# A change to a kernel

A Trainium2 kernel in raw Bass. Each change is traced through the code before it is run; then its result is given, and at the end why.

## The inputs

From the reference program:

~~~python
D_MODEL = 2048
BATCH = 1
SEQ = 256
DEPTH = 1
DEC_BATCH = 8
DEC_SEQ = 4
PAST_LEN = 2048
PAGE_SIZE = 128
MIX_WIDTH = D_MODEL
GLA_WIDTH = MIX_WIDTH // 2
GLA_HEADS = 4
GLA_DV = GLA_WIDTH // GLA_HEADS
GLA_DK = GLA_DV // 2
GLA_GATE_RANK = 16
GLA_TAU = 16.0
GLA_CHUNK = 16
MOBA_WIDTH = MIX_WIDTH - GLA_WIDTH
MOBA_HEADS = 8
MOBA_DH = MOBA_WIDTH // MOBA_HEADS
MOBA_BLOCK = 256
MOBA_TOPK = 3
MOBA_QBLOCK = 16
PEER_HEADS = 8
PEER_NKEYS = 128
PEER_EXPERTS = PEER_NKEYS * PEER_NKEYS
PEER_TOPK = 16
PEER_QDIM = 128
PEER_TOKEN_BLOCK = 128
PLE_DIM = 256
RMS_EPS = 1e-6
IN_WIDTHS = (GLA_HEADS * GLA_DK, GLA_HEADS * GLA_DK, GLA_WIDTH, GLA_WIDTH, GLA_GATE_RANK,
             MOBA_WIDTH, MOBA_WIDTH, MOBA_WIDTH)
IN_TOTAL = sum(IN_WIDTHS)
kernel_name = 'hymba_gla_moba_peer_decode_step'
_drawn_inputs = setup_inputs
def setup_inputs(seed: int = 0) -> dict:
    key = jax.random.key(seed)
    ks = jax.random.split(key, 24)
    n_pages = PAST_LEN // PAGE_SIZE
    n_used = DEC_BATCH * n_pages
    n_phys = n_used + (n_used + 3) // 4
    D = D_MODEL
    gla_k = GLA_HEADS * GLA_DK
    def nrm(k, shape, s=1.0):
        return s * jax.random.normal(k, shape, jnp.float32)
    return {
        'x_prompt': nrm(ks[0], (BATCH, SEQ, D)),
        'x_sample': nrm(ks[1], (DEC_BATCH, DEC_SEQ, D)),
        'cache_k': nrm(ks[2], (DEPTH, n_phys, PAGE_SIZE, MOBA_HEADS, MOBA_DH)),
        'cache_v': nrm(ks[3], (DEPTH, n_phys, PAGE_SIZE, MOBA_HEADS, MOBA_DH)),
        'state_gla': nrm(ks[4], (DEPTH, DEC_BATCH, GLA_HEADS, GLA_DK, GLA_DV)),
        'page_table': jax.random.permutation(ks[5], n_phys)[:n_used].reshape(DEC_BATCH, n_pages).astype(jnp.int32),
        'p_prompt': nrm(ks[6], (DEPTH, BATCH, SEQ, PLE_DIM)),
        'p_sample': nrm(ks[7], (DEPTH, DEC_BATCH, DEC_SEQ, PLE_DIM)),
        'g_mix': 1.0 + nrm(ks[8], (DEPTH, D), 0.1),
        'w_in': nrm(ks[9], (DEPTH, D, IN_TOTAL), D ** -0.5),
        'w_gate_up': nrm(ks[10], (DEPTH, GLA_GATE_RANK, gla_k), GLA_GATE_RANK ** -0.5),
        'b_gate': nrm(ks[11], (DEPTH, gla_k), 0.1),
        'g_gla_out': 1.0 + nrm(ks[12], (DEPTH, GLA_DV), 0.1),
        'w_out': nrm(ks[13], (DEPTH, MIX_WIDTH, D), MIX_WIDTH ** -0.5),
        'g_ffn': 1.0 + nrm(ks[14], (DEPTH, D), 0.1),
        'w_peer_q': nrm(ks[15], (DEPTH, D, PEER_HEADS * PEER_QDIM), D ** -0.5),
        'peer_sub_keys': nrm(ks[16], (DEPTH, PEER_HEADS, 2, PEER_NKEYS, PEER_QDIM // 2), (PEER_QDIM // 2) ** -0.5),
        'peer_u': nrm(ks[17], (DEPTH, PEER_EXPERTS, D), D ** -0.5),
        'peer_v': nrm(ks[18], (DEPTH, PEER_EXPERTS, D), PEER_HEADS ** -0.5),
        'w_ple_gate': nrm(ks[19], (DEPTH, D, D), D ** -0.5),
        'w_ple_proj': nrm(ks[20], (DEPTH, PLE_DIM, D), PLE_DIM ** -0.5),
        'g_final': 1.0 + nrm(ks[21], (D,), 0.1),
    }
def setup_inputs(seed=0):
    import zlib
    import numpy as np
    out = dict(_drawn_inputs(seed))
    spreads = {}
    factors = {}
    for name, (base, spread) in spreads.items():
        noise = np.random.default_rng([zlib.crc32(name.encode()), seed]).standard_normal(out[name].shape)
        drawn = base * np.exp(spread * noise) if base else spread * noise
        out[name] = __import__('jax').numpy.asarray(drawn.astype(out[name].dtype))
    for name, factor in factors.items():
        out[name] = (out[name] * factor).astype(out[name].dtype)
    return out
~~~

## The kernel

This version passes the check below. Parts that the changes do not touch are left out, as marked.

~~~python
from contextlib import ExitStack
import numpy as np
import concourse.bass as bass
from concourse import mybir
F32 = mybir.dt.float32
I32 = mybir.dt.int32
U32 = mybir.dt.uint32
ALU = mybir.AluOpType
ACT = mybir.ActivationFunctionType
AX = mybir.AxisListType
P = 128
D = 2048
KT = D // P
T = 256
DB, TQ = 8, 4
TS = DB * TQ
N = T + TS
# ... lines 18 to 20 left out
GH, GDK, GDV = 4, 128, 256
MH, DH = 8, 128
RANK = 16
# ... lines 24 to 31 left out
QG, KG, RG, VG, QM, KM, VM = 0, 4, 8, 16, 24, 32, 40
OT = VG
NIN = 48
# ... lines 35 to 38 left out
SLOTS = 4
# ... lines 40 to 52 left out
ZW = 32
class Link:
    def __init__(self, eng, sem):
        self.eng, self.sem, self.n, self.turn, self.per = eng, sem, 0, None, 0
    def count(self):
        return self.n if self.turn is None else self.turn * self.per + self.n
    def __call__(self, ins):
        self.n += 1
        ins.then_inc(self.sem, 1)
        self.eng.wait_ge(self.sem, self.count())
    def enter(self, turn, per):
        self.turn, self.per, self.first = turn, per, self.n
# ... lines 65 to 68 left out
def program(nc, A, O):
    ctx = ExitStack()
    with ctx:
        def sb(name, shape, dt=F32):
            return ctx.enter_context(nc.sbuf_tensor(name, shape, dt))
        def sem(name):
            return ctx.enter_context(nc.semaphore(name))
# ... lines 76 to 79 left out
        ident = sb("ident", [P, P])
# ... lines 81 to 83 left out
        states = sb("states", [P, 3, GH * GDV])
# ... lines 85 to 89 left out
        bgate = sb("bgate", [P, GH])
        pages = sb("pages", [1, DB * NPG], I32)
        small = sb("small", [P, 64])
        ebend = sb("ebend", [P, GH, DB])
        qe = sb("qe", [P, GH, TS])
        tokb = sb("tokb", [TS, DB])
        fold = sb("fold", [P, TS])
        proj = big[:, 0:NIN * N].rearrange("p (j n) -> p j n", n=N)
        vnat = big[:, NIN * N:NIN * N + 3 * D].rearrange("p (t c) -> p t c", c=D)
        kept = ([vnat[:, t, i * 512:(i + 1) * 512] for t in range(3) for i in range(2)] +
# ... lines 100 to 102 left out
        chunk = [r[:, i * GH * N:(i + 1) * GH * N].rearrange("p (h n) -> p h n", n=N)
                 for r in (flatx, flata) for i in range(4)]
        cumb, dist_e, eq, ek = chunk[0:4]
        late23 = wring[:, 2:SLOTS, :].rearrange("p s w -> p (s w)")
        qs, ks = (late23[:, i * GH * N:(i + 1) * GH * N].rearrange("p (h n) -> p h n", n=N) for i in range(2))
        osq = flatx[:, 0:8 * N].rearrange("p (j n) -> p j n", n=N)
        st = states[:, :, :].rearrange("p s c -> p (s c)")
        gatt, gatt_s, gatt_top = st[:, 0:1024], st[0:TS, 1024:1152], st[:, 1152:1664]
        gtmp, gtmp_s = st[:, 1664:2688], st[0:TS, 2688:2816]
        gsp = st[:, 1024:2048]
# ... lines 113 to 119 stand in the diff
        kpage = ([big[:, r * 1024:(r + 1) * 1024] for r in range(6)] + [states[:, r, :] for r in (1, 2)] +
                 [kflat[:, r * 1024:(r + 1) * 1024] for r in range(8)])
        vmflat = big[:, VM * N:VM * N + 2 * 1024]
# ... lines 123 to 129 stand in the diff
        late = flatx[:, GH * N:]
        sbias, sprobT, so = (late[:, a:b] for a, b in ((0, 512), (1024, 1536), (1536, 2560)))
        sown = late[0:TS, 2560:2560 + DB * TS].rearrange("p (b k) -> p b k", k=TS)
        sownp, sownT = late[0:TS, 2816:2848], late[0:TS, 2848:2880]
        rows = late[:, 2880:3072]
# ... lines 135 to 171 left out
        two = big[:, r0:r0 + 2 * P].rearrange("p (s k) -> p s k", k=P)
# ... lines 173 to 195 left out
        sq1 = proj[:, 0:KT, :]
# ... lines 197 to 206 left out
        home_of = {j: (again + homes[TRANSIENT:])[p] for p, j in enumerate(GATE_ORDER)}
# ... lines 208 to 219 left out
        raw = kflat[:, 0:KT * N].rearrange("p (k n) -> p k n", n=N)
        wz = kflat[:, KT * N:KT * N + KT * ZW].rearrange("p (k r) -> p k r", r=ZW)
        zT = st[:, 0:N]
        wgu = st[:, 512:1024]
        ps = ctx.enter_context(nc.psum_tensor("ps", [P, 8, 512], F32))
        epsc = small[:, 20:21]
        def sems(text):
            return [sem(n) for n in text.split()]
        subk_in = sem("subk_in")
        const_in, x_again, late_in, ple_in = sems("const_in x_again late_in ple_in")
        x_in = [sem(f"x_in{q}") for q in range(4)]
        sums_done, attn_in, gproj_free, gbank_free = sems("sums_done attn_in gproj_free gbank_free")
        gproj_in = [sem(f"gproj_in{j}") for j in range(2)]
        snat_out, snat_mm = sems("snat_out snat_mm")
        w_in = [sem(f"w_in{k}") for k in range(SLOTS)]
        w_slots_free = sem("w_slots_free")
        banks_free = sem("banks_free")
# ... lines 237 to 243 left out
        kend_in, kexp_out, kend_t, kend_out = sems("kend_in kexp_out kend_t kend_out")
        og_mm, og_out, gs_mm, gs_out = sems("og_mm og_out gs_mm gs_out")
        state_in = [sem(f"state_in{i}") for i in range(2)]
        state_out, states_gone, vb_done, state_mm, state_new = sems("state_out states_gone vb_done state_mm state_new")
# ... lines 248 to 250 left out
        k_in = [sem(f"k_in{i}") for i in range(4)]
        v_in = [sem(f"v_in{i}") for i in range(3)]
# ... lines 253 to 259 left out
        u_in = [sem(f"u_in{k}") for k in range(UR)]
        vt_in = [sem(f"vt_in{k}") for k in range(VR)]
        top_done, exp_done, late_idx, u_read, gelu_done, coef_done = sems("top_done exp_done late_idx u_read gelu_done coef_done")
        diag_set, pe_units, yn_out, yt_mm, yt_out = sems("diag_set pe_units yn_out yt_mm yt_out")
        sig_done, gate_done, el_done, sqr_done, ssq_mm, tile_mm = sems("sig_done gate_done el_done sqr_done ssq_mm tile_mm")
        pass_in = [sem(f"pass_in{k}") for k in range(3)]
        wple_in = ([(pass_in[p % 3], 16 * (p // 3 + 1)) for p in range(8)] +
                   [(w_in[k], (NMO + NOUT) // SLOTS * 16 + (64 if k < 2 else 0) + 16) for k in range(SLOTS)] +
                   [(x_in[k], 32) for k in range(4)])
        again_in = [sem(f"again_in{k}") for k in range(3)] + gproj_in
        again_at = [16] * 3 + [NGL // 2 * 16 + 16] * 2
        sq_summed = sem("sq_summed")
        sample_step = sem("sample_step")
        dve_own, act_own, stored, kv_stored, waits_over = sems("dve_own act_own stored kv_stored waits_over")
        HS_OUT, HST_MM, HST_OUT, GATES_MM, GATES_OUT, HS_NEW, HS_SQ, SS_MM, SS_OUT, YS_READY = range(1, 11)
        block = ctx.enter_context(nc.Block())
        TT = [(0, P), (P, P), (T, TS)]
        NG = NPG // 4
        vbank = (0, 1, 2, 3, 0, 1, 4, 5, 3, 0, 4, 5)
        gbank = [(3, 0)[n % 2] for n in range(NGL - LATE_TILES)] + [2] * LATE_TILES
        place = [n if n < 8 else VG + n - 8 if n < 16 else RG + n - 16 for n in range(NGL)]
# ... lines 281 to 294 left out
        def _(sp):
            consts = ((ident[:, :], A["ident"]), (masks[:, :, :], A["masks"]),
                      (gffn[:, :], A["g_ffn"]), (gfin[:, :], A["g_fin"]),
                      (ggla[:, :], A["g_gla"]), (bgate[:, :], A["b_gate"]), (pages[:, :], A["pages"]),
                      (wz, A["w_z"]), (wgu, A["w_gu"]), (tokb[:, :], A["tokb"]), (fold[:, :], A["fold"]))
# ... lines 300 to 373 left out
            sp.dma_start(ofrequest, A["ofrequest"]).then_inc(late_in, 16)
            sp.wait_ge(vt_out, 6)
            for t, (lo, n) in enumerate(TT):
                sp.dma_start(O["v_new"][lo:lo + n, :], vnat[0:n, t, 1024:2048]).then_inc(kv_stored, 16)
            sp.dma_start(O["k_new"], proj[:, KM:KM + MH, :]).then_inc(kv_stored, 16)
# ... lines 379 to 497 left out
        def _(act):
# ... lines 499 to 504 left out
            def copy_out(i, first, dst):
                for k in range(SLOTS):
                    act.wait_ge(w_slots_free, (i + first) * SLOTS + k + 1 + SLOTS)
                    act.activation(dst[:, bass.ds(i * SLOTS + k, 1), :].rearrange("p a n -> p (a n)"), ps[:, k, 0:N],
                                   ACT.Copy).then_inc(banks_free, 1)
            def value_out(m):
                t, q = (m % 6) // 2, m % 2
                lo, n = TT[t]
                act.wait_ge(vt_done, m + 1)
                act.activation(vnat[0:n, t, (2 * (m < 6) + q) * 512:(2 * (m < 6) + q + 1) * 512], ps[0:n, vbank[m], :], ACT.Copy).then_inc(vt_out, 1)
# ... lines 515 to 521 left out
            act.activation(zT, ps[:, 6, 0:N], ACT.Copy).then_inc(z_out, 1)
            act.wait_ge(const_in, 16 * NCONST)
            act.wait_ge(gate_mm, 1)
            for h in range(GH):
                act.activation(eq[:, h, :], ps[:, 4 + h, 0:N],
                               ACT.Identity, bias=bgate[:, h:h + 1]).then_inc(gate_out, 1)
            act.wait_ge(gate_out, GH)
# ... lines 529 to 532 left out
            with act.Fori(1, NMO // SLOTS) as i:
                copy_out(i, 0, proj[:, NIN - NMO:NIN, :])
            for m in range(6):
                value_out(m)
            def gla_out(n):
                act.wait_ge(gproj_free, n + 1)
                act.activation(proj[:, place[n], :], ps[:, gbank[n], 0:N], ACT.Copy).then_inc(gbank_free, 1)
# ... lines 540 to 543 left out
            def probabilities_out(b):
                act.wait_ge(pT_mm, b + 1)
                act.activation(sprobT, ps[:, 4, :], ACT.Copy).then_inc(pT_out, 1)
                act.activation(sownT, ps[0:TS, 5, 0:TS], ACT.Copy).then_inc(pT_out, 1)
# ... lines 548 to 557 left out
            act.activation(kendT, kendT, ACT.Exp).then_inc(kexp_out, 1)
            act.activation(qe[:, :, :], cumb[:, :, T:N], ACT.Exp).then_inc(kexp_out, 1)
            act.activation(ebend[:, :, :], cumb[:, :, T + TQ - 1:N:TQ], ACT.Exp).then_inc(kexp_out, 1)
# ... lines 561 to 567 left out
            def prompt_exps(h):
# ... lines 569 to 571 left out
                act.activation(pbias[s], pdist, ACT.Copy, scale=2.0 ** (-8.0 * (h + 1) / MH)).then_inc(pb_done, 1)
                act.wait_ge(pq_s, h + 1)
                for q, (lo, n) in enumerate(((0, P), (P, 2 * P))):
                    act.activation(pprob[s][:, lo:lo + n], pprob[s][:, lo:lo + n], ACT.Exp, bias=small[:, 4 * s + q:4 * s + q + 1],
                                   accum_out=small[:, 8 + 4 * s + q:9 + 4 * s + q]).then_inc(pe_done, 1)
            def prompt_copies(h):
                act.wait_ge(pt_mm, h + 1)
                act.activation(pprobT[h % 2], ps[:, 7, 0:384], ACT.Copy).then_inc(pt_out, 1)
                act.wait_ge(po_mm, h + 1)
                act.activation(proj[:, OT + 8 + h, 0:T], ps[:, 7, 0:T], ACT.Copy).then_inc(po_out, 1)
            act.wait_ge(late_in, 32)
# ... lines 583 to 591 stand in the diff
                if m >= MH - LATE_TILES:
                    gla_out(2 * MH + m)
            prompt_copies(MH - 1)
            act.wait_ge(gbank_free, 2 + NGL)
            act.activation(proj[:, RG:RG + 8, :], proj[:, RG:RG + 8, :], ACT.Silu).then_inc(silu_done, 1)
            for h in range(GH):
                act.wait_ge(og_out, 2 * h + 2)
                act.activation(osq[:, 2 * h:2 * h + 2, :], proj[:, OT + 2 * h:OT + 2 * h + 2, :], ACT.Square).then_inc(og_sq, 1)
            for h in range(GH):
                act.wait_ge(og_ssum, h + 1)
                act.activation(ek[:, h, :], ps[:, 6 + h % 2, 0:N], ACT.Sqrt, bias=epsc, scale=1.0 / GDV).then_inc(og_rt, 1)
            root(2)
            act.wait_ge(gs_mm, 1)
            own(act.activation(gsp[:, 0:512], ps[:, 4, :], ACT.Copy))
            act.activation(gsp[:, 512:1024], ps[:, 5, :], ACT.Copy).then_inc(gs_out, 1)
            def query_copied(h):
                act.wait_ge(query_mm, h + 1)
                act.activation(qpT[:, h, :], ps[:, h % 2, 0:N], ACT.Copy).then_inc(query_out, 1)
            def scores_copied(h):
                act.wait_ge(score_mm, h + 1)
                for hf in range(2):
                    act.activation(scores01[:, h, :, hf, :], ps[:, 2 + 2 * (h % 2) + hf, 0:2 * P].rearrange("p (t k) -> p t k", k=P),
                                   ACT.Copy).then_inc(score_out, 1)
            def turned(t):
                for q in range(4):
                    act.wait_ge(cn_mm, 4 * t + q + 1)
                    act.activation(cnat[:, t, q * 512:(q + 1) * 512], ps[:, 4 + q, :], ACT.Copy).then_inc(cn_out, 1)
# ... lines 619 to 642 left out
            for q in range(4):
                act.wait_ge(score_mm, PH + q + 1)
                act.activation(scores2[:, q // 2, 4 * (q % 2):4 * (q % 2) + 4].rearrange("p a k -> p (a k)"), ps[:, q, :], ACT.Copy).then_inc(score_out, 1)
            turned(2)
            def embedding_out(m):
                act.wait_ge(emb_mm, m + 1)
                if m < 4:
                    act.activation(cnat[:, 0, m * 512:(m + 1) * 512], ps[:, 1 + m % 3, :], ACT.Copy).then_inc(emb_out, 1)
                elif m == 4:
                    act.activation(embs, ps[:, 1 + m % 3, :], ACT.Copy).then_inc(emb_out, 1)
                else:
                    act.wait_ge(u_read, 2 * P)
                    act.activation(cnat[:, 1, (m - 5) * 512:(m - 4) * 512], ps[:, 1 + m % 3, :], ACT.Copy).then_inc(emb_out, 1)
            def diagonals(a, b):
                for j in range(a, b):
# ... lines 658 to 660 left out
                    token, n = (ident, P) if j < 2 * P else (fold, TS)
                    act.activation(diag[:, j % 4, 0:n], token[:, :], ACT.Copy, scale=coef[:, j:j + 1]).then_inc(diag_set, 1)
                    if j - 2 in EMB_AT[:-1]:
                        embedding_out(EMB_AT.index(j - 2))
            def natural_out(t):
                act.wait_ge(pe_units, (t + 1) * P)
                for c in range(4):
                    act.activation(ynat[t][:, c * 512:(c + 1) * 512], ps[:, 4 * t + c, :], ACT.Copy).then_inc(yn_out, 1)
# ... lines 669 to 706 left out
            act.activation(hs, ps[:, 0, :], ACT.Copy).then_inc(sample_step, 1)
            act.wait_ge(sample_step, HST_MM)
            act.activation(hsT, ps[:, 1, :], ACT.Copy).then_inc(sample_step, 1)
# ... lines 710 to 716 left out
        def _(pe):
# ... lines 718 to 745 left out
            for kt in range(KT):
                c = kt % 4
                mm = pe.matmul(ps[c * ZW:(c + 1) * ZW, 6, 0:N], wz[:, kt, :], aT[:, kt, :], start=(kt < 4), stop=(kt >= KT - 4),
                               tile_position=(0, c * ZW), skip_group_check=True)
# ... lines 750 to 773 left out
            pe.wait_ge(gate_out, GH)
# ... lines 775 to 779 left out
            def turn_value(m):
                t, q = (m % 6) // 2, m % 2
                lo, n = TT[t]
# ... lines 783 to 818 left out
            def turn(b):
# ... lines 820 to 823 left out
                pe.transpose(ps[0:TS, 5, 0:TS], sownp, ident[0:TS, 0:TS]).then_inc(pT_mm, 1)
# ... lines 825 to 839 left out
            def values(b, g):
# ... lines 841 to 845 left out
                for c in range(2):
                    for j in range(4):
                        mm = pe.matmul(ps[j * TS:(j + 1) * TS, 6 + c, :], sprobT[:, g * P + j * TS:g * P + (j + 1) * TS],
                                       vpage[4 * ((4 * b + g) % 3) + j][:, c * 512:(c + 1) * 512], start=(g == 0), stop=(g == NG - 1 and j != 2 + c),
                                       tile_position=(0, j * TS))
                mm.then_inc(v_free, 1)
                if g == NG - 1:
                    for c in range(2):
                        j = 2 + c
                        mm = pe.matmul(ps[j * TS:(j + 1) * TS, 6 + c, :], sownT, vnat[0:TS, 2, 1024 + c * 512:1024 + (c + 1) * 512],
                                       start=False, stop=True, tile_position=(0, j * TS))
                    mm.then_inc(pv_done, 1)
            def own_heads(b):
                pe.wait_ge(so_out, 2 * b + 2)
                for c in range(2):
                    mm = pe.matmul(ps[c * TS:(c + 1) * TS, 1, :], spread[:, 28 - b * TQ:60 - b * TQ], so[:, c * 512:(c + 1) * 512],
                                   start=(b == 0), stop=(b == DB - 1), tile_position=(0, c * TS), skip_group_check=True)
# ... lines 863 to 899 left out
            for h in range(MH):
                mm = pe.matmul(ps[:, 2, h * TS:(h + 1) * TS], onat[:, (h % 4) * DH:(h % 4 + 1) * DH], ident[0:2 * TS, (h // 4) * TS:(h // 4 + 1) * TS],
# ... lines 902 to 904 left out
            def level(m):
                pe.wait_ge(lev_in, m + 1)
                q_, k_ = (qs, ks) if m else (proj[:, QG:QG + 4, :], proj[:, KG:KG + 4, :])
                if m == len(LEVELS) + 1:
                    for h in range(GH):
                        mm = pe.matmul(ps[:, 0, h * P:(h + 1) * P], k_[:, h, 0:P], q_[:, h, P:T], start=True, stop=True)
                else:
                    for t in range(2):
                        for h in range(GH):
                            mm = pe.matmul(ps[:, t, h * P:(h + 1) * P], k_[:, h, t * P:(t + 1) * P],
                                           q_[:, h, t * P:(t + 1) * P], start=True, stop=True)
                if m <= 2:
                    for h in range(GH):
                        mm = pe.matmul(ps[0:TS, 2, h * TS:(h + 1) * TS], k_[:, h, T:N], q_[:, h, T:N], start=True, stop=True)
                mm.then_inc(lev_mm, 1)
            def request_state(b):
                pe.wait_ge(state_in[b % 2], (b // 2 + 1) * 16)
# ... lines 922 to 933 stand in the diff
                    pe.wait_ge(pq_s, h)
                pe.matmul(ps[:, 6, 0:P], proj[:, QM + h, 0:P], proj[:, KM + h, 0:P], start=True, stop=True)
                pe.matmul(ps[:, 6, P:3 * P], proj[:, QM + h, P:T], proj[:, KM + h, 0:T], start=True, stop=True).then_inc(pq_mm, 1)
            def prompt_values(h):
                s = h % 2
# ... lines 939 to 941 left out
                for c in range(3):
                    mm = pe.transpose(ps[:, 7, c * P:(c + 1) * P], pprob[s][:, c * P:(c + 1) * P], ident[:, :])
                mm.then_inc(pt_mm, 1)
                pe.wait_ge(pt_out, h + 1)
                v0, v1 = (vnat[:, t, 1024 + h * DH:1024 + (h + 1) * DH] for t in range(2))
                pe.matmul(ps[:, 7, 0:P], v0, pprobT[s][:, 0:P], start=True, stop=True)
                pe.matmul(ps[:, 7, P:T], v0, pprobT[s][:, P:2 * P], start=True, stop=False)
                pe.matmul(ps[:, 7, P:T], v1, pprobT[s][:, 2 * P:3 * P], start=False, stop=True).then_inc(po_mm, 1)
# ... lines 950 to 959 stand in the diff
                prompt_scores(m)
                if tile:
                    gla_tile(tile, 0)
                request_state(m)
# ... lines 964 to 970 left out
            for c in range(2):
                mm = pe.transpose(ps[:, 3, 256 + c * P:256 + (c + 1) * P], snat[:, c * P:(c + 1) * P], ident[:, :])
# ... lines 973 to 975 left out
            for j in range(8):
# ... lines 977 to 980 left out
                v0, v1, v2 = (vnat[0:n, t, h * GDV + c * P:h * GDV + (c + 1) * P] for t, (_, n) in enumerate(TT))
# ... lines 982 to 986 left out
            for h in range(GH):
# ... lines 988 to 993 left out
            def out_half(k, half):
                for kt in range(8 * half, 8 * half + 8):
                    if not half:
                        pe.wait_ge(og_done, kt + 1)
                    mm = pe.matmul(ps[:, k, 0:N], wring[:, k, kt * P:(kt + 1) * P], proj[:, OT + kt, :], start=(kt == 8), stop=(kt == 7))
# ... lines 999 to 1006 left out
            with pe.Fori(1, NOUT // SLOTS) as i:
                tiles(i, W_OUT, proj[:, OT:OT + KT, :])
            sum_squares(2)
            for h in range(GH):
                for t in range(2):
                    mm = pe.matmul(ps[:, 4 + h // 2, (h % 2) * GDV:(h % 2 + 1) * GDV], kend[:, t, h * P:(h + 1) * P],
                                   vnat[:, t, h * GDV:(h + 1) * GDV], start=(t == 0), stop=(t == 1))
# ... lines 1014 to 1045 left out
            def turn_normed(t):
                lo, n = TT[t]
# ... lines 1048 to 1166 left out
        def _(dve):
            own = Link(dve, dve_own)
            dve.memset(epsc, EPS).then_inc(eps_set, 1)
            def normalise(n, src, dst, gain, then):
                dve.wait_ge(roots, n)
                own(dve.reciprocal(rstd[:, :], rstd[:, :]))
                for kt in range(KT):
                    dve.scalar_tensor_tensor(out=dst[:, kt, :], in0=src[:, kt, :], scalar=gain[:, kt:kt + 1],
                                             in1=rstd[:, :], op0=ALU.mult, op1=ALU.mult).then_inc(then, 1)
# ... lines 1176 to 1179 left out
            for kt in range(KT):
                if kt % 4 == 0:
                    dve.wait_ge(x_in[kt // 4], 16)
                dve.tensor_scalar(raw[:, kt, :], xT[:, kt, :], gmix[:, kt:kt + 1], None, ALU.mult).then_inc(raw_set, 1)
# ... lines 1184 to 1190 left out
            for k in range(SLOTS):
                dve.wait_ge(w_slots_free, SLOTS + k + 1)
                dve.tensor_tensor(proj[:, NIN - NMO + k, :], ps[:, k, 0:N], rstd[:, :], ALU.mult).then_inc(banks_free, 1)
            dve.wait_ge(gate_out, GH)
# ... lines 1195 to 1212 left out
            def queries(b):
                dve.tensor_copy(qpad.rearrange("p (h x) -> p h x", x=TS + TQ)[:, :, 0:TQ],
                                proj[:, QM:QM + MH, bass.ds(T + b * TQ, TQ)]).then_inc(qp_done, 1)
            def keep_scores(b):
# ... lines 1217 to 1219 left out
                dve.scalar_tensor_tensor(out=kept[b], in0=bank, scalar=SCALE, in1=sbias, op0=ALU.mult, op1=ALU.add).then_inc(kept_in, 1)
            def attended(b):
# ... lines 1222 to 1225 left out
                for c in range(2):
                    dve.scalar_tensor_tensor(out=so[:, c * 512:(c + 1) * 512].rearrange("p (h k) -> p h k", k=DH),
                                             in0=ps[:, 6 + c, :].rearrange("p (h k) -> p h k", k=DH), scalar=small[:, 18:19],
                                             in1=ofhead[:, 4 * c:4 * c + 4].rearrange("p (h o) -> p h o", o=1).broadcast_to([P, 4, DH]),
                                             op0=ALU.mult, op1=ALU.mult).then_inc(so_out, 1)
            def softmax(b):
# ... lines 1232 to 1234 left out
                own(dve.scalar_tensor_tensor(out=sownp, in0=ps[0:TS, 5, 2 * TS:3 * TS], scalar=SCALE, in1=sown[:, b, :], op0=ALU.mult, op1=ALU.add))
# ... lines 1236 to 1246 left out
                for r in (1, 2):
                    own(dve.scalar_tensor_tensor(out=sel, in0=iot, scalar=idf[:, r:r + 1], in1=sel, op0=ALU.is_equal, op1=ALU.add))
                dve.tensor_scalar(sel, sel, -1.0, -NEG, ALU.add, ALU.mult).then_inc(sel_in, 1)
                dve.wait_ge(sel_mm, b + 1)
                s_ = kept[b].rearrange("q (g k) -> q g k", k=PAGE)
                own(dve.tensor_tensor(s_, s_, ps[:, 2, 0:NG].rearrange("q (g o) -> q g o", o=1).broadcast_to([P, NG, PAGE]), ALU.add))
# ... lines 1253 to 1255 left out
                dve.tensor_scalar(negmax, negmax, ownmax, -1.0, ALU.max, ALU.mult).then_inc(top_in, 1)
# ... lines 1257 to 1275 left out
            dve.tensor_copy(proj[:, OT + 8:OT + 16, T:N], ps[:, 2, 0:MH * TS].rearrange("p (h t) -> p h t", t=TS)).then_inc(sot_out, 1)
            for h in range(GH):
                dve.tensor_scalar(kendT[:, h, 0:T], cumb[:, h, 0:T], -1.0, cumb[:, h, T - 1:T], ALU.mult, ALU.add)
                b_ = cumb[:, h, T:N].rearrange("p (b x) -> p b x", x=TQ)
                ins = dve.tensor_tensor(kendT[:, h, T:N].rearrange("p (b x) -> p b x", x=TQ), b_[:, :, TQ - 1:TQ].broadcast_to([P, DB, TQ]), b_, ALU.subtract)
            ins.then_inc(kend_in, 1)
            dve.wait_ge(gbank_free, 2 + NGL - LATE_TILES)
            dve.tensor_scalar(proj[:, QG:QG + 4, :], proj[:, QG:QG + 4, :], float(GDK) ** -0.5, None, ALU.mult).then_inc(lev_in, 1)
            dve.wait_ge(lev_in, 1)
            def distances(m):
# ... lines 1286 to 1288 left out
                for h in range(GH):
# ... lines 1290 to 1292 left out
            def decayed(m):
                n = N if m < 2 else T
                dve.wait_ge(exps_out, m + 1)
                dve.tensor_tensor(qs[:, :, 0:n], proj[:, QG:QG + 4, 0:n], eq[:, :, 0:n], ALU.mult)
                dve.tensor_tensor(ks[:, :, 0:n], proj[:, KG:KG + 4, 0:n], ek[:, :, 0:n], ALU.mult).then_inc(lev_in, 1)
                dve.wait_ge(lev_in, m + 2)
            def add_level(m):
# ... lines 1300 to 1303 left out
                mask = ident if m == 0 else masks[:, m - 1, :]
# ... lines 1305 to 1308 left out
                for c, n, w, to, tmp in parts:
                    mk = mask[0:n, 0:w].rearrange("p (o t) -> p o t", o=1).broadcast_to([n, GH, w])
                    ins = dve.tensor_tensor(v(tmp if m else to, w), v(ps[0:n, c, 0:GH * w], w), mk, ALU.mult)
                own(ins)
                if m:
                    for c, n, w, to, tmp in parts:
                        ins = dve.tensor_tensor(to, to, tmp, ALU.add)
# ... lines 1316 to 1322 stand in the diff
            def request_state(b):
                dve.wait_ge(state_mm, b + 1)
# ... lines 1325 to 1331 stand in the diff
                dve.wait_ge(pb_done, h + 1)
                dve.wait_ge(pq_mm, h + 1)
                if h >= 2:
                    dve.wait_ge(pt_mm, h - 1)
                own(dve.scalar_tensor_tensor(out=pprob[s], in0=ps[:, 6, 0:384], scalar=SCALE, in1=pbias[s], op0=ALU.mult, op1=ALU.add))
                dve.tensor_reduce(small[:, 4 * s:4 * s + 1], pprob[s][:, 0:P], AX.X, ALU.max, negate=True)
                dve.tensor_reduce(small[:, 4 * s + 1:4 * s + 2], pprob[s][:, P:3 * P], AX.X, ALU.max, negate=True).then_inc(pq_s, 1)
            def prompt_probabilities(h):
# ... lines 1340 to 1342 left out
                dve.tensor_scalar(pprob[s][:, 0:P], pprob[s][:, 0:P], small[:, 8 + 4 * s:9 + 4 * s], None, ALU.mult)
                dve.tensor_scalar(pprob[s][:, P:3 * P], pprob[s][:, P:3 * P], small[:, 9 + 4 * s:10 + 4 * s], None, ALU.mult).then_inc(pp_done, 1)
            distances(0)
            dve.wait_ge(kexp_out, 3)
            dve.wait_ge(late_in, 32)
            own(dve.tensor_tensor(qe[:, :, :], qe[:, :, :], proj[:, QG:QG + 4, T:N], ALU.mult))
# ... lines 1349 to 1362 stand in the diff
            dve.tensor_copy(snat, ps[:, 3, 0:GDV]).then_inc(snat_out, 1)
            prompt_probabilities(MH - 1)
            add_level(len(LEVELS) + 1)
            dve.wait_ge(snat_mm, 1)
            for c in range(2):
                ins = dve.tensor_copy(proj[:, OT + c:OT + 8:2, T:N], ps[:, 3, 256 + c * P:256 + (c + 1) * P].rearrange("p (h t) -> p h t", t=TS))
            own(ins)
            for j in range(8):
                o_, b_ = proj[:, OT + j, :], ps[:, 4 + j % 2, 0:N]
# ... lines 1372 to 1375 left out
                dve.tensor_tensor(o_[:, T:N], o_[:, T:N], b_[:, T:N], ALU.add).then_inc(og_out, 1)
            dve.wait_ge(silu_done, 1)
            for h in range(GH):
                dve.wait_ge(og_rt, h + 1)
                own(dve.reciprocal(ek[:, h, :], ek[:, h, :]))
                for j in (2 * h, 2 * h + 1):
                    ins = dve.scalar_tensor_tensor(out=proj[:, OT + j, :], in0=proj[:, OT + j, :], scalar=ggla[:, j % 2:j % 2 + 1],
                                                   in1=ek[:, h, :], op0=ALU.mult, op1=ALU.mult)
                own(ins)
                for j in (2 * h, 2 * h + 1):
                    dve.tensor_tensor(proj[:, OT + j, :], proj[:, OT + j, :], proj[:, RG + j, :], ALU.mult).then_inc(og_done, 1)
# ... lines 1387 to 1391 left out
            with dve.Fori(0, NOUT // SLOTS) as i:
                own.enter(i, 2 * SLOTS)
                for k in range(SLOTS):
                    dve.wait_ge(w_slots_free, (i + W_OUT) * SLOTS + k + 1 + SLOTS)
                    x_ = xT[:, bass.ds(i * SLOTS + k, 1), :].rearrange("p a n -> p (a n)")
                    dve.tensor_tensor(x_, x_, ps[:, k, 0:N], ALU.add).then_inc(banks_free, 1)
# ... lines 1398 to 1402 left out
            def top16(lists, values, index):
                for r in range(2):
                    at = slice(8 * r, 8 * r + 8)
                    for l, x in enumerate(lists):
# ... lines 1407 to 1409 left out
                    for l, x in enumerate(lists):
# ... lines 1411 to 1413 left out
                    if r == 0:
                        for l, x in enumerate(lists):
# ... lines 1416 to 1424 left out
            def top_pairs(head):
                column = head * PK
                own(dve.tensor_tensor(cand.rearrange("p (i j) -> p i j", j=16),
                                      half[:, 0, :].rearrange("p (i o) -> p i o", o=1).broadcast_to([P, 16, 16]),
                                      half[:, 1, :].rearrange("p (o j) -> p o j", o=1).broadcast_to([P, 16, 16]), ALU.add))
# ... lines 1430 to 1433 left out
                dve.tensor_scalar(negm[:, head:head + 1], top1[:, 0:1], -1.0, None, ALU.mult)
# ... lines 1435 to 1440 left out
                for s in range(2):
                    ins = dve.tensor_tensor(onehot[:, s], onehot[:, s], halff[:, s].rearrange("p (o i) -> p o i", o=1).broadcast_to([P, 16, 16]), ALU.mult)
# ... lines 1443 to 1451 left out
            def coefficients(turn_):
                c = slice(turn_ * UNITS, (turn_ + 1) * UNITS)
                dve.wait_ge(gelu_done, turn_ + 1)
                dve.tensor_tensor(coef[:, c], weight[:, c], ghid[:, c], ALU.mult).then_inc(coef_done, 1)
# ... lines 1456 to 1467 left out
            def add_back(t):
                lo, n = TT[t]
# ... lines 1470 to 1508 left out
            def gated(j):
# ... lines 1510 to 1513 left out
                dve.tensor_tensor(e_, e_, pairs(gate[j % 2]), ALU.mult).then_inc(gate_done, 1)
                dve.wait_ge(gate_done, j + 1)
                dve.tensor_tensor(e_, e_, pairs(xT[:, GATE_ORDER[j], 0:T]), ALU.add).then_inc(el_done, 1)
                if j:
                    square_added(j - 1)
            def square_added(j):
# ... lines 1520 to 1522 left out
                else:
                    dve.wait_ge(sq_summed, j)
                    dve.tensor_tensor(sqa, sqa, sqr[j % 2], ALU.add).then_inc(sq_summed, 1)
# ... lines 1526 to 1552 left out
            for j in range(NPLE):
                dve.scalar_tensor_tensor(out=emb[:, j, :, :], in0=emb[:, j, :, :], scalar=gfin[:, j:j + 1], in1=pairs(rstd[:, 0:T]),
                                         op0=ALU.mult, op1=ALU.mult).then_inc(y_ready, 1)
            dve.wait_ge(sample_step, HST_MM)
            dve.wait_ge(sample_step, GATES_OUT)
            own(dve.tensor_tensor(gates, gates, embs, ALU.mult))
            dve.tensor_tensor(hs, hs, gates, ALU.add).then_inc(sample_step, 1)
            dve.wait_ge(sample_step, SS_OUT)
            own(dve.reciprocal(ssum, ssum))
            dve.scalar_tensor_tensor(out=hs, in0=hs, scalar=ssum, in1=gfins, op0=ALU.mult, op1=ALU.mult).then_inc(sample_step, 1)
def _weight_tiles(w):
    r, c = w.shape
    return w.reshape(r // P, P, c // P, P).transpose(2, 1, 0, 3).reshape(c // P, P, -1)
def _features(x):
    return x.T.reshape(-1, P, x.shape[0]).transpose(1, 0, 2)
def _constants():
    s, t = np.arange(P)[:, None], np.arange(P)[None, :]
    masks = [((s >> m) == (t >> m)) & ((s >> (m - 1)) % 2 == 0) & ((t >> (m - 1)) % 2 == 1) for m in LEVELS]
    q, k = np.arange(P)[:, None], np.arange(T)[None, :]
    dist = [np.where(q + P * i >= k, k - q - P * i, NEG) for i in range(2)]
    slope = 2.0 ** (-8.0 * np.arange(1, MH + 1) / MH)
    row_slope, row_q = np.repeat(slope, TQ)[:, None], np.tile(np.arange(TQ), MH)[:, None]
    past = (row_slope * (np.arange(PAST)[None, :] - PAST - row_q)).reshape(TS, NPG // 4, 4, PAGE).transpose(2, 0, 1, 3).reshape(P, -1)
    row = np.arange(P)[:, None]
    of_query = row % TS == np.arange(TS)
    pair = [of_query & (row // 64 == a) for a in range(2)]
    page = [of_query & (row // TS == j) for j in range(4)]
    tok = np.arange(TS)
    own = [np.where((tok // TQ == b) & (tok % TQ <= row_q), row_slope * (tok % TQ - row_q), NEG) for b in range(DB)]
    f = lambda a: np.ascontiguousarray(a, dtype=np.float32)
    return {
        "ident": f(np.eye(P)),
        "masks": f(np.stack(masks, 1)),
        "pdist": f(np.concatenate([dist[0][:, 0:P], dist[1]], 1)),
        "sbias": f(past),
        "sown": f(np.stack(own, 1)),
        "rows": f(np.concatenate(pair + page, 1)),
        "torows": f(np.concatenate([pair[0].T, pair[1].T, of_query.T], 1)),
# ... lines 1591 to 1597 stand in the diff
    import concourse.bacc as bacc
    from concourse.bass_utils import run_bass_kernel_spmd
    x = {k: np.asarray(v) for k, v in inputs.items()}
    w_in = x["w_in"][0]
    c = np.cumsum([0, 512, 512, 1024, 1024, RANK, 1024, 1024, 1024])
    col = lambda i: w_in[:, c[i]:c[i + 1]]
    gain = lambda g: g.reshape(-1, P).T
    tokens = np.concatenate([x["x_prompt"].reshape(T, D), x["x_sample"].reshape(TS, D)])
    ple = np.concatenate([x["p_prompt"].reshape(T, PLE), x["p_sample"].reshape(TS, PLE)])
    arrays = {
        "xT": _features(tokens),
        "pleT": _features(ple),
        "w_in": _weight_tiles(np.concatenate([col(0), col(1), col(2), col(3), col(5), col(6), col(7)], 1)),
        "w_z": np.pad(col(4).reshape(KT, P, RANK).transpose(1, 0, 2), ((0, 0), (0, 0), (0, ZW - RANK))),
        "w_gu": np.tile(np.pad(x["w_gate_up"][0], ((0, ZW - RANK), (0, 0))), (4, 1)),
# ... lines 1613 to 1620 left out
        "w_plen": x["w_ple_gate"][0].reshape(KT, P, D),
        "g_fins": np.repeat(x["g_final"].reshape(4, 1, 512), TS, axis=1).reshape(P, 512),
        "w_pp": x["w_ple_proj"][0].reshape(PLE // P, P, D).transpose(1, 0, 2),
        "subk": x["peer_sub_keys"][0].transpose(1, 3, 0, 2).reshape(P, PH, PKEYS),
        "u": x["peer_u"][0],
        "vt": x["peer_v"][0],
        "kT": x["cache_k"][0].transpose(0, 3, 2, 1).reshape(-1, DH, MH * PAGE),
        "v": x["cache_v"][0].reshape(-1, PAGE, MH * DH),
        "pages": x["page_table"].reshape(1, DB * NPG),
        "s0": x["state_gla"][0].transpose(0, 2, 1, 3).reshape(DB, GDK, GH * GDV),
        **_constants(),
    }
    arrays = {"in_" + k: np.ascontiguousarray(v) for k, v in arrays.items()}
    outs = {"y": (P, 2, KT * P), "y_s": (P, 512), "k_new": (P, MH, N), "v_new": (N, MH * DH), "s_prompt": (GDK, GH * GDV), "s_new": (DB, GDK, GH * GDV)}
# ... lines 1635 to 1639 left out
    y = r["out_y"].reshape(P, 2, KT, P).transpose(1, 3, 2, 0).reshape(T, D)
    y_s = r["out_y_s"].reshape(4, TS, 512).transpose(1, 0, 2).reshape(TS, D)
    k_new = r["out_k_new"].transpose(2, 1, 0)
    v_new = r["out_v_new"].reshape(N, MH, DH)
    state = lambda s: s.reshape(-1, GDK, GH, GDV).transpose(0, 2, 1, 3)[None]
    return (y.reshape(1, T, D), y_s.reshape(DB, TQ, D), k_new[:T].reshape(1, 1, T, MH, DH),
            v_new[:T].reshape(1, 1, T, MH, DH), state(r["out_s_prompt"]), k_new[T:].reshape(1, DB, TQ, MH, DH),
            v_new[T:].reshape(1, DB, TQ, MH, DH), state(r["out_s_new"]))
~~~

## The check

Each version is built for the chip and then run in the instruction-level simulator with its race detector on. The run must end, and the outputs must be finite and agree with the reference within bounds. A version can fail by a data race, a semaphore race, a deadlock, NaN or inf, wrong values, a read of memory that it has not written, or a refusal by the build. The simulator fills memory that was never written with NaN and refuses most reads of bytes that still belong to an earlier tile.

## Change 1, to the kernel above

~~~diff
--- before.py
+++ after.py
@@ -113,7 +113,8 @@
         pdist = late23[:, 2304:2688]
         pbias = [late23[:, 2688 + i * 384:3072 + i * 384] for i in range(2)]
         pprob = [late23[:, 3456 + i * 384:3840 + i * 384] for i in range(2)]
-        ofrequest = late23[:, 4224:4224 + DB * TS]
+        ofrequest = late23[:, 4224:4224 + DB * TS + DB]
+        ofstrip = ofrequest[:, DB * TS:]
         qeb = [st[:, 2816 + i * P:2816 + (i + 1) * P] for i in range(2)]
         snat = st[:, 2816:3072]
         kflat = big[:, NIN * N + 3 * D:NIN * N + 3 * D + 8 * 1024]
@@ -123,7 +124,9 @@
         vpage = ([kflat[:, r * 1024:(r + 1) * 1024] for r in range(8)] + [vmflat[:, r * 1024:(r + 1) * 1024] for r in range(2)] +
                  [states[:, r, :] for r in (1, 2)])
         gstate = [kflat[:, i * 1024:(i + 1) * 1024] for i in range(2)]
-        vb = [kflat[0:TS, (2 + i) * 1024:(3 + i) * 1024] for i in range(2)]
+        vb = [kflat[:, 2048 + i * GDV:2048 + (i + 1) * GDV] for i in range(2)]
+        strips = kflat[:, 2560:2944]
+        vstrip, kstrip = strips[:, 0:GDV], strips[:, GDV:GDV + GDK]
         kend = kflat[:, 4096:4096 + 3 * 512].rearrange("p (t c) -> p t c", c=512)
         kendT = kflat[:, 5632:5632 + GH * N].rearrange("p (h n) -> p h n", n=N)
         pprobT = [kflat[:, 6784 + i * 384:7168 + i * 384] for i in range(2)]
@@ -583,9 +586,12 @@
             for m in range(len(LEVELS) + 1):
                 decays(m)
                 if m == 0:
-                    for t, (lo, n) in enumerate(TT):
+                    for t in range(3):
                         act.wait_ge(kend_t, t + 1)
-                        act.activation(kend[0:n, t, :], ps[0:n, 4 + t, :], ACT.Copy).then_inc(kend_out, 1)
+                        if t < 2:
+                            act.activation(kend[:, t, :], ps[:, 4 + t, :], ACT.Copy).then_inc(kend_out, 1)
+                        else:
+                            act.activation(strips, ps[:, 4 + t, 0:GDV + GDK], ACT.Copy).then_inc(kend_out, 1)
                 prompt_exps(m)
                 if m:
                     prompt_copies(m - 1)
@@ -922,12 +928,16 @@
                 pe.wait_ge(vb_done, b + 1)
                 if b:
                     pe.wait_ge(state_new, b)
+                def state_update(h):
+                    return pe.matmul(ps[:, 4 + h % 2, (h // 2) * GDV:(h // 2 + 1) * GDV], kstrip[h * TS:(h + 1) * TS, :],
+                                     vb[b % 2][h * TS:(h + 1) * TS, :], start=True, stop=True, tile_position=(h * TS, 0), skip_group_check=True)
+                state_update(0)
+                state_update(1)
                 for h in range(GH):
                     pe.matmul(ps[h * TS:(h + 1) * TS, 3, 0:GDV], qeb[b % 2][:, h * TS:(h + 1) * TS], gstate[b % 2][:, h * GDV:(h + 1) * GDV],
                               start=(b == 0), stop=(b == DB - 1), tile_position=(0, h * TS), skip_group_check=True)
-                for h in range(GH):
-                    mm = pe.matmul(ps[:, 4 + h // 2, (h % 2) * GDV:(h % 2 + 1) * GDV], kend[0:TS, 2, h * P:(h + 1) * P],
-                                   vb[b % 2][:, h * GDV:(h + 1) * GDV], start=True, stop=True)
+                state_update(2)
+                mm = state_update(3)
                 mm.then_inc(state_mm, 1)
             def prompt_scores(h):
                 if h:
@@ -950,10 +960,15 @@
             pe.wait_ge(vt_out, 12)
             level(0)
             pe.wait_ge(kend_in, 2)
-            for t, (lo, n) in enumerate(TT):
+            for t in range(2):
                 for h in range(GH):
-                    mm = pe.transpose(ps[0:n, 4 + t, h * P:(h + 1) * P], kendT[:, h, lo:lo + n], ident[:, :])
+                    mm = pe.transpose(ps[:, 4 + t, h * P:(h + 1) * P], kendT[:, h, t * P:(t + 1) * P], ident[:, :])
                 mm.then_inc(kend_t, 1)
+            for c, of in enumerate((lambda h: proj[:, VG + 2 * h, T:N], lambda h: proj[:, VG + 2 * h + 1, T:N], lambda h: kendT[:, h, T:N])):
+                for h in range(GH):
+                    mm = pe.matmul(ps[h * TS:(h + 1) * TS, 6, c * P:(c + 1) * P], of(h), ident[:, :], start=True, stop=True,
+                                   tile_position=(0, h * TS), skip_group_check=True)
+            mm.then_inc(kend_t, 1)
             pe.wait_ge(kend_out, 3)
             for m in range(len(LEVELS) + 1):
                 tile = 2 * MH + m if m >= MH - LATE_TILES else None
@@ -1316,7 +1331,9 @@
                     own(ins)
                 dve.sem_inc(lev_out, 1)
             def own_values(b):
-                dve.tensor_scalar(vb[b % 2], vnat[0:TS, 2, 0:1024], tokb[:, b:b + 1], None, ALU.mult)
+                if b == 0:
+                    dve.wait_ge(kend_out, 3)
+                dve.tensor_scalar(vb[b % 2], vstrip, ofstrip[:, b:b + 1], None, ALU.mult)
                 dve.tensor_tensor(qeb[b % 2].rearrange("p (h t) -> p h t", t=TS), qe[:, :, :],
                                   ofrequest[:, b * TS:(b + 1) * TS].rearrange("p (o t) -> p o t", o=1).broadcast_to([P, GH, TS]),
                                   ALU.mult).then_inc(vb_done, 1)
@@ -1325,7 +1342,7 @@
                 for h in range(GH):
                     s_ = gstate[b % 2][:, h * GDV:(h + 1) * GDV]
                     ins = dve.scalar_tensor_tensor(out=s_, in0=s_, scalar=ebend[:, h, b:b + 1],
-                                                   in1=ps[:, 4 + h // 2, (h % 2) * GDV:(h % 2 + 1) * GDV], op0=ALU.mult, op1=ALU.add)
+                                                   in1=ps[:, 4 + h % 2, (h // 2) * GDV:(h // 2 + 1) * GDV], op0=ALU.mult, op1=ALU.add)
                 ins.then_inc(state_new, 1)
             def prompt_scores(h):
                 s = h % 2
@@ -1349,14 +1366,17 @@
             dve.tensor_tensor(kendT, kendT, proj[:, KG:KG + 4, :], ALU.mult).then_inc(kend_in, 1)
             dve.wait_ge(vt_out, 12)
             for m in range(len(LEVELS) + 1):
-                own_values(m)
                 if m:
                     request_state(m - 1)
                 prompt_scores(m)
                 if m:
                     prompt_probabilities(m - 1)
                 add_level(m)
+                if m == 0:
+                    own_values(0)
                 decayed(m)
+                if m + 1 < DB:
+                    own_values(m + 1)
                 if m < len(LEVELS):
                     distances(m + 1)
             request_state(DB - 1)
@@ -1591,7 +1611,8 @@
         "alike": f(row % TS == row.T % TS),
         "tokb": f(tok[:, None] // TQ == np.arange(DB)),
         "spread": f(np.concatenate([np.arange(60) == 28 + row % TQ, row % TS // TQ == np.arange(MH)], 1)),
-        "ofrequest": f(np.tile((tok[None, :] // TQ == np.arange(DB)[:, None]).reshape(1, -1), (P, 1))),
+        "ofrequest": f(np.concatenate([np.tile((tok[None, :] // TQ == np.arange(DB)[:, None]).reshape(1, -1), (P, 1)),
+                                       row % TS // TQ == np.arange(DB)], 1)),
         "fold": f(np.arange(P)[:, None] % TS == tok),
     }
 def kernel(**inputs):
~~~

### Trace

1. Hunks in order.
   - `ofrequest` grows from 256 to 264 columns of `late23`; `ofstrip` names the last 8.
   - `vb` becomes two [128, 256] buffers at `kflat` 2048:2304 and 2304:2560. `strips` is 2560:2944: `vstrip` 2560:2816, `kstrip` 2816:2944.
   - ACT: the third `kend_out` copy now moves bank 6, columns 0:384, all partitions, into `strips`.
   - PE `request_state`: four K=32 matmuls at row tiles 0/32/64/96 into banks 4 and 5, placed around the four bank-3 matmuls.
   - PE before the loop: the t=2 transposes become 12 matmuls into bank 6.
   - DVE `own_values`: waits `kend_out` 3 once and multiplies `vstrip` by `ofstrip`.
   - DVE `request_state`: bank and column of `in1` change.
   - DVE loop: `own_values` moves.
   - Host: the constant gets 8 more columns.

2. Space. `late23` spans two ring slots; the width of `wring` is left out. It must reach 4480 already, which is over 2 x 2048, so the slot is wider than a 2048-column weight tile. Whether 4488 fits is not printed. The constant is 256 + 8 = 264 columns on 128 rows, the same as the destination. `row % TS // TQ == np.arange(DB)` is [128, 8] and concatenates on axis 1. DVE already waits `late_in` 32 before reading any of it.

3. Overlap in `kflat`. `gstate` is 0:2048, `vb` 2048:2560, `strips` 2560:2944, `kend` 4096:5632, `kendT` 5632:6784, `pprobT` from 6784. The printed names are disjoint. The old `vb` held the same columns on partitions 0:32 only, so partitions 32:127 are new in this period. Earlier tenants there include `vpage`/`kpage`. PE reads those in the request attention, before the matmuls whose `kend_t` ACT waits for, and matmuls complete in program order. ACT's write of `strips` is therefore behind them. DVE's `vb` write is behind `kend_out` 3, hence behind the same reads. Names in the left-out lines 135 to 171 cannot be checked.

4. Do the strips hold the right data? For c=0,1 the stationary is `proj[:, VG + 2 * h + c, T:N]`, [128, 32], moving `ident`: out [32, 128] is its transpose at partitions 32h, columns 128c. That gives `vstrip[32h + t, d]` = v of head h. For c=2 `kendT[:, h, T:N]` lands in columns 256:384, which is `kstrip`. `OT = VG`, so is V already overwritten? The writers before this point touch `OT + 8` and up; `OT + 0..7` is written only after `snat_mm`. `place` puts tiles 8 to 15 in VG, and tiles 16 and up, the late tiles among them, in RG. PE has waited `vt_out` 12, which ACT raises after copying those V tiles, turned by PE. `kendT` is complete at `kend_in` 2. The data is present.

5. Bank 6 before the strips: DVE's `attended(b)` read it, and `own_heads` on PE waits `so_out` 2b+2, so the last read at b=7 is covered. After: `prompt_scores(0)` writes bank 6 behind `pe.wait_ge(kend_out, 3)`, which covers ACT's read. The four heads are different column tiles with the full 128 rows, and column tiles may share a bank. Each matmul starts and stops; `first_mm` clears bits, not data. All 128 partitions x 384 columns are written before ACT reads them.

6. `request_state` on PE. h=0: K=32 rows 0:32, output bank 4 columns 0:256. h=1: rows 32:64, bank 5 columns 0:256. h=2: rows 64:96, bank 4 columns 256:512. h=3: rows 96:128, bank 5 columns 256:512. DVE reads `ps[:, 4 + h % 2, (h // 2) * GDV:...]`, the same map. Operands start at partition h*32 and the output at partition 0, matching `tile_position=(h * TS, 0)`; the Trainium skill's TensorE page allows row starts 0/32/64/96. Each output is 256 fp32 columns, inside one bank.

7. Can two row tiles write one bank together? The PSUM page warns that this raises a collision. Neighbours: h=0 and h=1 are in banks 4 and 5. Between h=0 and h=2 stand four matmuls over all 128 rows (`tile_position=(0, h * TS)`, K=128) into bank 3. Each uses subarrays that h=0 also uses, and so must follow its streaming; h=2 shares subarrays with them in turn. The same separates h=1 from h=3. h=2 and h=3 differ in bank. From request b to b+1, `pe.wait_ge(state_new, b)` comes before h=0 and follows DVE's wait on `state_mm`, raised by the last matmul. A checker that demanded a semaphore even here would object, but the printed layout leaves no adjacent pair.

8. Bank 4/5 readers: for b=0 ACT's `kend` copies are covered by `kend_out` 3. For b=1, DVE's reads of request 0 end with `state_new` 1. Moving h=0 and h=1 ahead of the bank-3 group keeps them after both waits. `gstate` is updated only after `state_mm`, which follows the bank-3 reads in completion order.

9. `vb`/`qeb` reuse. Trip m=0 writes buffer 0, then buffer 1. Trip m=1: `request_state(0)` waits `state_mm` 1, then `own_values(2)` writes buffer 0, last read by PE request 0. Trip m=3: `state_mm` 3, then `own_values(4)` in buffer 0, read by request 2. Trip m=6: `state_mm` 6, `own_values(7)` in buffer 1, read by request 5. Trip m=7: 8 < 8 is false. `vb_done` totals 8, and PE needs 8 at b=7. Every reuse has its wait.

10. Deadlock? `own_values(0)` waits `kend_out` 3. ACT makes it after `decays(0)` and `kend_t` 3; PE makes `kend_t` before the loop. DVE's earlier `distances(0)` and `kend_in` feed both. In trip 0 DVE first does `prompt_scores(0)`, needing `pq_mm` 1 (PE, before `request_state(0)`) and `pb_done` 1 (ACT, after the copies). `add_level(0)` reads `level(0)`, issued by PE before the loop; its wait lines are left out. PE at `request_state(0)` then gets `vb_done` 1. For m=1, `own_values(1)` follows `decayed(0)`, which needs `exps_out` 1 from `decays(0)`, and that is no later than ACT's kend copies. At m=4, `own_values(4)` follows `decayed(3)`; ACT's `decays(3)` needs neither PE's request 4 nor `vb_done` 5. No cycle appears.

11. Values: S gets the sum over t of `kstrip[32h+t] x vstrip[32h+t] * (t // 4 == b)`, the same as the old product masked by `tokb`. The last readers of `kend` use t in 0,1, so unwritten `kend[:, 2]` is never read. `mm` in the ACT/PE hunks is always the last matmul issued. DVE runs both `own_values` instructions in order, with `vb_done` on the second.

12. Weighing: no printed line yields a fault. The riskiest new access is the pair of row tiles per bank (h=0/h=2 in bank 4), closed by the four full-row bank-3 matmuls between them and by `pe.wait_ge(state_new, b)` across requests. Left over are the unseen width of `wring` and unseen tenants of `kflat` 2048:2944. The forecast is a pass.

Verdict before the run: it passes the check (chance of passing: 84 in 100).

### Result

The version failed with a data race.

~~~text
PsumBankConflict: PSUM bank conflict (core 0): PE WRITE(ps) and the earlier PE WRITE(ps) both use PSUM bank 4, partitions 0-31, and nothing orders them: the earlier instruction is PE instruction #2288 and engine PE is only synchronized with PE instructions through #2287. PSUM collision: two Tensor Engine matmuls from different row tiles (stationary operands at SBUF partitions 0 and 64, tiling mode 32x128) write the same PSUM bank quadrant (partitions 0-127 and 0-127) without ordering. The PE array runs different row tiles of one tiling mode concurrently; on trn2 this is NRT error 1004 (PSUM_COLLISION) at 4 or more fp32 columns per matmul and silently wrong sums at 1-2 columns.
Prior Instruction I-9401 :  PE Matmult wait:S[vb_done]>=1 out=[dt.float32@ps_set+2048:[[4096, 128], [1, 256]]] in=[dt.float32@big_set+22016:[[28160, 32], [1, 256]], dt.float32@big_set+22784:[[28160, 32], [1, 128]]] start_tensor_calc=True stop_tensor_calc=True tile_size=(32, 128) tile_position=(0, 0) 
Current Instruction I-9407 :  PE Matmult out=[dt.float32@ps_set+2304:[[4096, 128], [1, 256]]] in=[dt.float32@big_set+1824256:[[28160, 32], [1, 256]], dt.float32@big_set+1825024:[[28160, 32], [1, 128]]] start_tensor_calc=True stop_tensor_calc=True tile_size=(32, 128) tile_position=(64, 0) 
~~~

## Trying a fix

I-9401, PE instruction #2288 with the wait `vb_done` >= 1, is `state_update(0)` of request 0: row tile 0, output 2048 = 4 x 512, bank 4 column 0. I-9407, row tile 64, output 2304, is `state_update(2)`: the same bank, column 256. PE is synchronized only through #2287. Step 7 took the four bank-3 matmuls between them as ordering, but queue order and shared subarrays supply no completion wait. The change's K=32 row tiles and bank map set it off; heads 1 and 3 share bank 5 likewise. A repair must wait for heads 0 and 1 before head 2. Banks 0 to 7 all have printed uses in this loop, so a semaphore suits better than new banks. `kend_t` stands at 3 when the loop starts and can count on.

~~~diff
--- before.py
+++ after.py
@@ -933,8 +933,9 @@
                                      vb[b % 2][h * TS:(h + 1) * TS, :], start=True, stop=True, tile_position=(h * TS, 0), skip_group_check=True)
                 state_update(0)
-                state_update(1)
+                state_update(1).then_inc(kend_t, 1)
                 for h in range(GH):
                     pe.matmul(ps[h * TS:(h + 1) * TS, 3, 0:GDV], qeb[b % 2][:, h * TS:(h + 1) * TS], gstate[b % 2][:, h * GDV:(h + 1) * GDV],
                               start=(b == 0), stop=(b == DB - 1), tile_position=(0, h * TS), skip_group_check=True)
+                pe.wait_ge(kend_t, 4 + b)
                 state_update(2)
                 mm = state_update(3)
~~~

Head 1 raises `kend_t` to 4 + b, and matmuls complete in order, so the wait covers heads 0 and 1 before heads 2 and 3 write banks 4 and 5. ACT's waits for 1 to 3 precede `kend_out` 3, hence the new increments. The wait depends on PE alone, so it adds no cycle. Across requests `state_new` already orders the banks. Left-out uses of `kend_t` and faults later in the loop remain the risk; a pass is likely. Chance of passing: 86 in 100.

The patched version passed the check.

The run confirms that a completion wait between heads 1 and 2 closes the fault; the patched version was not run on a chip. The patch cures it: the program now waits where it did not, and the row tiles and bank map stay. The fault itself asks for less than the try said: head 2 must wait for head 0, and head 3 for head 1; the one wait covers both pairs. It gives up any overlap of heads 2 and 3 with heads 0 and 1, while the four bank-3 matmuls stay free to run before the wait. The increment could also sit on the last of those four, with more order than needed.

## Why change 1 failed

The deciding rule stands on the PSUM page of the Trainium skill: different row tiles cannot access one bank at the same time, and software has to synchronize them. Disjoint columns do not help.

Before the change all four updates read `kend[0:TS, 2, ...]` and `vb` at partitions 0:32, one row tile, so two heads could share a bank.

Whether this sequence harms a chip is unclear: the page measures concurrent row tiles of one tiling mode, and here four full-row matmuls of another shape stand between.

The trace in hindsight. Step 7 went wrong. It found the exact pair and the rule, then closed it with "Each uses subarrays that h=0 also uses, and so must follow its streaming". That is an inference about array occupancy, offered as an order of PSUM writes. Streaming is also not completion: the TensorE page says the drain of one matmul overlaps the fill of the next. The step even wrote that a checker demanding a semaphore "would object", and dismissed it with "the printed layout leaves no adjacent pair", though adjacency is not the rule.

The printed code showed the gap: between `state_update(0)` and `state_update(2)` there is no wait, and `state_new` orders only one request against the next. Step 12 repeated the false closure.

Step 6's map of row tiles and banks and step 8's order across requests hold.

To carry over. When a change splits matmuls over row tiles, list the output bank and quadrants of each. For any two different row tiles of one tiling mode that share one, look for a completion wait or an explicit drain between them, and do not accept disjoint columns or intervening matmuls into another bank as the order.
